# A change to a kernel

A Trainium2 kernel in Tile. Each change is traced through the code before it is run; then its result is given, and at the end why.

## The reference

~~~python
import jax, jax.numpy as jnp
from jax import lax
import numpy as np
D_MODEL = 1024
BATCH = 1
SEQ = 2048
DEPTH = 1
HEAD_DIM = 64
ATT_WIDTH = D_MODEL // 2
N_ATT_HEADS = ATT_WIDTH // HEAD_DIM
DIL_PATTERNS = ((128, 1), (512, 4), (2048, 16))
POOL_WIDTH = D_MODEL - ATT_WIDTH
POOL_WINDOWS = (2, 4, 8, 16)
N_POOL_GROUPS = len(POOL_WINDOWS)
POOL_GROUP_DIM = POOL_WIDTH // N_POOL_GROUPS
IN_WIDTH = 3 * ATT_WIDTH + POOL_WIDTH
MIX_WIDTH = ATT_WIDTH + POOL_WIDTH
D_FF = ((8 * D_MODEL // 3 + 127) // 128) * 128
CONV_WIDTH = 3
PLE_DIM = 256
EPS = 1e-6
kernel_name = "hybrid_dilated_attn_multiscale_pool_block"
def _rmsnorm(t, g):
    tf = t.astype(jnp.float32)
    inv = lax.rsqrt(jnp.mean(tf * tf, axis=-1, keepdims=True) + EPS)
    return (tf * inv * g.astype(jnp.float32)).astype(t.dtype)
def _alibi_slopes(n_heads):
    return jnp.exp2(-8.0 * (jnp.arange(n_heads, dtype=jnp.float32) + 1.0) / n_heads)
def _dilated_branch(q, k, v, slopes, window, dil):
    B, S, H, Dh = q.shape
    span = window // dil
    unit = span * dil
    Sp = -(-S // unit) * unit
    L = Sp // dil
    nb = L // span
    pad = ((0, 0), (0, Sp - S), (0, 0), (0, 0))
    def blocks(t):
        return jnp.pad(t, pad).reshape(B, nb, span, dil, H, Dh)
    def with_prev(t):
        prev = jnp.pad(t, ((0, 0), (1, 0), (0, 0), (0, 0), (0, 0), (0, 0)))[:, :nb]
        return jnp.concatenate([prev, t], axis=2)
    qb = blocks(q)
    kk = with_prev(blocks(k))
    vv = with_prev(blocks(v))
    s = jnp.einsum('bnqrhd,bnkrhd->bnrhqk', qb, kk,
                   preferred_element_type=jnp.float32)
    qi = jnp.arange(span)[:, None]
    kj = jnp.arange(2 * span)[None, :]
    diff = qi + span - kj
    blk = jnp.arange(nb)[:, None, None]
    valid = (diff >= 0) & (diff <= span) & (blk * span - span + kj[None] >= 0)
    dist = (diff * dil).astype(jnp.float32)
    s = s - slopes[:, None, None] * dist
    s = jnp.where(valid[:, None, None], s, -jnp.inf)
    m = jnp.max(s, axis=-1, keepdims=True)
    e = jnp.exp(s - m)
    den = jnp.sum(e, axis=-1)
    o = jnp.einsum('bnrhqk,bnkrhd->bnqrhd', e, vv.astype(jnp.float32))
    den_t = jnp.transpose(den, (0, 1, 4, 2, 3))
    m_t = jnp.transpose(m[..., 0], (0, 1, 4, 2, 3))
    o = o / den_t[..., None]
    o = o.reshape(B, Sp, H, Dh)[:, :S]
    return o, m_t.reshape(B, Sp, H)[:, :S], den_t.reshape(B, Sp, H)[:, :S]
def _dilated_attention(q, k, v, slopes):
    outs, maxes, dens = [], [], []
    for window, dil in DIL_PATTERNS:
        o, m, d = _dilated_branch(q, k, v, slopes, window, dil)
        outs.append(o)
        maxes.append(m)
        dens.append(d)
    o = jnp.stack(outs)
    m = jnp.stack(maxes)
    d = jnp.stack(dens)
    w = d * jnp.exp(m - jnp.max(m, axis=0, keepdims=True))
    w = w / jnp.sum(w, axis=0, keepdims=True)
    return jnp.sum(w[..., None] * o, axis=0)
def _multiscale_pool(u, pool_w, pool_scale):
    B, S, _ = u.shape
    ug = u.astype(jnp.float32).reshape(B, S, N_POOL_GROUPS, POOL_GROUP_DIM)
    cs0 = jnp.pad(jnp.cumsum(ug, axis=1), ((0, 0), (1, 0), (0, 0), (0, 0)))
    upper = cs0[:, 1:]
    t = jnp.arange(S)
    diffs = []
    for g, w in enumerate(POOL_WINDOWS):
        lower = jnp.pad(cs0[:, :, g], ((0, 0), (w - 1, 0), (0, 0)))[:, :S]
        count = jnp.minimum(t + 1, w).astype(jnp.float32)[None, :, None]
        diffs.append((upper[:, :, g] - lower) / count - ug[:, :, g])
    dlt = jnp.stack(diffs, axis=2).astype(u.dtype)
    y = jnp.einsum('bsgc,gce->bsge', dlt, pool_w)
    y = y * pool_scale.reshape(N_POOL_GROUPS, POOL_GROUP_DIM)
    return y.reshape(B, S, POOL_WIDTH)
def _shift(t, s):
    if s == 0:
        return t
    return jnp.pad(t, ((0, 0), (s, 0), (0, 0)))[:, :t.shape[1]]
def _causal_dwconv(t, w, b):
    y = b
    for kk in range(CONV_WIDTH):
        y = y + w[kk] * _shift(t, CONV_WIDTH - 1 - kk)
    return y
def setup_inputs(seed: int = 0) -> dict:
    key = jax.random.key(seed)
    ks = jax.random.split(key, 20)
    f32 = jnp.float32
    def nrm(k, shape, scale):
        return jax.random.normal(k, shape, f32) * scale
    return {
        "x": nrm(ks[0], (BATCH, SEQ, D_MODEL), 1.0),
        "p": nrm(ks[1], (DEPTH, BATCH, SEQ, PLE_DIM), 1.0),
        "ln_mix": 1.0 + nrm(ks[2], (DEPTH, D_MODEL), 0.02),
        "w_in": nrm(ks[3], (DEPTH, D_MODEL, IN_WIDTH), D_MODEL ** -0.5),
        "pool_w": nrm(ks[4], (DEPTH, N_POOL_GROUPS, POOL_GROUP_DIM, POOL_GROUP_DIM), POOL_GROUP_DIM ** -0.5),
        "pool_scale": 1.0 + nrm(ks[5], (DEPTH, POOL_WIDTH), 0.1),
        "w_out": nrm(ks[6], (DEPTH, MIX_WIDTH, D_MODEL), MIX_WIDTH ** -0.5),
        "ln_ffn": 1.0 + nrm(ks[7], (DEPTH, D_MODEL), 0.02),
        "w_up": nrm(ks[8], (DEPTH, D_MODEL, 2 * D_FF), D_MODEL ** -0.5),
        "conv_w": nrm(ks[9], (DEPTH, CONV_WIDTH, 2 * D_FF), CONV_WIDTH ** -0.5),
        "conv_b": nrm(ks[10], (DEPTH, 2 * D_FF), 0.02),
        "w_down": nrm(ks[11], (DEPTH, D_FF, D_MODEL), D_FF ** -0.5),
        "ln_ple": 1.0 + nrm(ks[12], (DEPTH, D_MODEL), 0.02),
        "w_ple_gate": nrm(ks[13], (DEPTH, D_MODEL, D_MODEL), D_MODEL ** -0.5),
        "w_ple": nrm(ks[14], (DEPTH, PLE_DIM, D_MODEL), PLE_DIM ** -0.5),
        "ln_final": 1.0 + nrm(ks[15], (D_MODEL,), 0.02),
    }
def reference(x, p, ln_mix, w_in, pool_w, pool_scale, w_out, ln_ffn, w_up, conv_w, conv_b,
              w_down, ln_ple, w_ple_gate, w_ple, ln_final):
    B, S, _ = x.shape
    slopes = _alibi_slopes(N_ATT_HEADS)
    h = x
    for i in range(DEPTH):
        hn = _rmsnorm(h, ln_mix[i])
        z = hn @ w_in[i]
        q = z[..., :ATT_WIDTH].reshape(B, S, N_ATT_HEADS, HEAD_DIM) * (HEAD_DIM ** -0.5)
        k = z[..., ATT_WIDTH:2 * ATT_WIDTH].reshape(B, S, N_ATT_HEADS, HEAD_DIM)
        v = z[..., 2 * ATT_WIDTH:3 * ATT_WIDTH].reshape(B, S, N_ATT_HEADS, HEAD_DIM)
        u = z[..., 3 * ATT_WIDTH:]
        att = _dilated_attention(q, k, v, slopes).reshape(B, S, ATT_WIDTH).astype(h.dtype)
        pool = _multiscale_pool(u, pool_w[i], pool_scale[i]).astype(h.dtype)
        h = h + jnp.concatenate([att, pool], axis=-1) @ w_out[i]
        hn = _rmsnorm(h, ln_ffn[i])
        up = _causal_dwconv(hn @ w_up[i], conv_w[i], conv_b[i])
        gate, val = jnp.split(up, 2, axis=-1)
        h = h + (jax.nn.silu(gate) * val) @ w_down[i]
        g = jax.nn.sigmoid(_rmsnorm(h, ln_ple[i]) @ w_ple_gate[i])
        h = h + g * (p[i] @ w_ple[i])
    return _rmsnorm(h, ln_final)
_drawn_inputs = setup_inputs
def setup_inputs(seed=0):
    import zlib
    import numpy as np
    out = dict(_drawn_inputs(seed))
    spreads = {}
    factors = {'ln_mix': 4.524, 'ln_ffn': 4.694, 'conv_b': 4.798, 'ln_ple': 8.0, 'ln_final': 2.861}
    for name, (base, spread) in spreads.items():
        noise = np.random.default_rng([zlib.crc32(name.encode()), seed]).standard_normal(out[name].shape)
        drawn = base * np.exp(spread * noise) if base else spread * noise
        out[name] = __import__('jax').numpy.asarray(drawn.astype(out[name].dtype))
    for name, factor in factors.items():
        out[name] = (out[name] * factor).astype(out[name].dtype)
    return out
~~~

## The kernel

This version passes the check below. Parts that the changes do not touch are left out, as marked.

~~~python
import itertools
import math
from contextlib import ExitStack
import concourse.bass as bass
import concourse.tile as tile
from concourse import mybir
from concourse.masks import make_identity
from concourse._compat import with_exitstack
F32 = mybir.dt.float32
F32R = mybir.dt.float32r
AF = mybir.ActivationFunctionType
ALU = mybir.AluOpType
PSUM = bass.MemoryType.PSUM
DRAM = bass.MemoryType.DRAM
P = 128
# ... lines 16 to 23 left out
CH = 512
# ... lines 25 to 44 left out
class Ticker:
    def __init__(self):
        self.todo = []
    def later(self, n, fn):
        self.todo.append([n, fn])
# ... lines 50 to 68 left out
def rms_scale(nc, g, st, acc, n=CH):
    nj = n // P
    accs = acc if isinstance(acc, list) else [acc]
    for j in range(nj):
        for i, a in enumerate(accs):
# ... lines 74 to 100 left out
def spread(nc, pool, g, bc, dgs, n=CH):
    nj = n // P
    for i, dg in enumerate(dgs):
# ... lines 104 to 136 left out
def phase_project(tc, g, xT, w_in, pool_w, rcnt):
    nc = tc.nc
    tk = g.ticker
    NZ, NV = 6, 3
    chunks = [(0, 256), (256, 256)] + [(t, CH) for t in range(CH, S, CH)]
    with ExitStack() as ctx:
# ... lines 143 to 166 left out
        def fetch(c, grp, k):
# ... lines 168 to 175 left out
            nc.sync.dma_start(raw, w_in[k * P : (k + 1) * P, grp * 512 : (grp + 1) * 512])
# ... lines 177 to 202 left out
                else:
                    xt = sb.tile([P, 4, CH], F32, tag="x", bufs=2, name=f"x{c}_{hf}")
                st.tiles.append(xt)
                m = 2 if c == 0 else 4
                for a in range(0, 4, m):
                    ka = slice(4 * hf + a, 4 * hf + a + m)
                    nc.sync.dma_start(xt[:, a : a + m, :n], xT[ka, :, t0 : t0 + n].rearrange("k p t -> p k t"))
                    if c == 0:
                        fetch_to(2 * hf + a // 2)
                st.xs += [xt[:, k, :] for k in range(4)]
            return st
        def square(st, k):
            if st.acc is None:
                st.acc = sb.tile([P, CH], F32, tag="acc", name="acc")
            eng = nc.gpsimd if st is first and k % 2 else None
            add_square(nc, sb, st.acc, st.xs[k][:, : st.n], k == 0, 1, zt if st is first else None, eng)
        def scale(st):
            st.pw = rms_scale(nc, g, psum1.tile([P, CH], F32, tag="st", name="st"), st.acc, st.n)
            st.dgs = spread_prep(nc, g, sb, st.pw, st.n)
        def spread_(st):
            st.inv = spread(nc, None, g, psum1.tile([P, CH], F32, tag="st", name="bc"), st.dgs, st.n)[:, : st.n]
        def norm_a(st, k):
            xk = st.xs[k][:, : st.n]
            if st.scaled:
                gain = g.vec[:, V_MIX + k : V_MIX + k + 1]
                nc.vector.scalar_tensor_tensor(xk, xk, gain, st.inv[:, : st.n], op0=ALU.mult, op1=ALU.mult)
            else:
                nc.vector.tensor_tensor(xk, xk, st.inv[:, : st.n], op=ALU.mult)
        def norm_b(st, k):
            hi = sb.tile([P, CH], F32R, tag="hnh", bufs=KD, name=f"hnh{k}")
            lo = sb.tile([P, CH], F32R, tag="hnl", bufs=KD, name=f"hnl{k}")
            n = st.n
            st.hn[k] = hi[:, :n], lo[:, :n]
            if st.scaled:
                nc.scalar.copy(hi, st.xs[k])
                st.low = lambda: nc.vector.tensor_tensor(lo, st.xs[k], fp(hi), op=ALU.subtract)
                return
            gain = g.vec[:, V_MIX + k : V_MIX + k + 1]
            nc.scalar.activation(hi[:, :n], st.xs[k][:, :n], AF.Copy, scale=gain)
            st.low = lambda: nc.vector.scalar_tensor_tensor(
                lo[:, :n], st.xs[k][:, :n], gain, fp(hi[:, :n]), op0=ALU.mult, op1=ALU.subtract
            )
        order = []
        for c, grps in enumerate(GROUPS):
            if c == 4:
                order += [(c, "x", m) for m in range(28)]
            order += [(c, grp, k) for grp in grps for k in range(KD)]
        wants = []
        for i, (c, grp, k) in enumerate(order):
            if grp == "x" and QUADS[k // HK][1][0] == "t":
                wants.append((i - 4 if k < 11 else i, c, grp, k))
            elif c == 0 or grp == 3:
                wants.append((i, c, grp, k))
        raws, fetched = {}, [0]
        def fetch_to(i):
            while fetched[0] < len(wants) and wants[fetched[0]][0] <= i:
                _, c, grp, k = wants[fetched[0]]
                raws[c, grp, k] = fetch(c, grp, k)
                fetched[0] += 1
        done = [0]
        def ahead(i):
            while done[0] < len(wants) and wants[done[0]][0] <= i:
                w, c, grp, k = wants[done[0]]
                done[0] += 1
                fetch_to(w)
                raw = raws.pop((c, grp, k))
                if grp == "x":
                    held[grp, k] = load_w(sb, raw, grp, k, "wu", 3, nc.gpsimd if QUADS[k // HK][1] == "t3" else nc.vector)
                    continue
                low = ACFG["low"][min(c, 2)][grp][k % 2]
                low = nc.vector if low else nc.gpsimd
                if grp < 3:
                    held[grp, k] = load_w(wres, raw, grp, k, f"w{grp}", HK if grp == 1 else KD, low)
                else:
                    held[grp, k] = load_w(sb, raw, grp, k, "wu", 3, low)
            fetch_to(i + ACFG["ld"] if i < 8 * 3 - ACFG["ld"] - ACFG["la"] - 1 else i + ACFG["lu"])
        sums = []
        def quad_sums(q):
            b = []
            def load():
# ... lines 283 to 289 stand in the diff
                o, x, y = ((b11, b12, b11), (b12, b22, b12), (b22, b22, b11), (b21, b21, b22))[n]
                nc.vector.tensor_tensor(o, x, y, op=ALU.subtract)
# ... lines 292 to 298 stand in the diff
            for n in range(4):
                sums[i0 * KD + step0 + n] = parts[1 + n]
        def emit_q(row, j, src):
            hi, lo = zpair("q", CH)
            nc.scalar.activation(hi, src, AF.Copy, scale=QSCALE)
            nc.vector.scalar_tensor_tensor(lo, src, QSCALE, fp(hi), op0=ALU.mult, op1=ALU.subtract)
            cs = slice(row * CH, (row + 1) * CH)
            rdma(nc, g.qh[j][:, cs], hi)
            rdma(nc, g.ql[j][:, cs], lo)
        def emit_k(row, j, src):
            hi, lo = (by_residue(z) for z in zpair("k", CH))
            pr = src.rearrange("p (j r) -> p r j", r=4)
            nc.scalar.copy(hi, pr)
            nc.vector.tensor_tensor(lo, pr, fp(hi), op=ALU.subtract)
            rdma(nc, residues(g.kk[j][:, 0], row * CH, CH), hi)
            rdma(nc, residues(g.kk[j][:, 1], row * CH, CH), lo)
        def pair(old, new):
            n = nbank[0]
            ta, tb = (n + 1, n + 2, "st", n - 3), (n - 2, n - 1, n, "py")
            A = [by_tag(t, "za") for t in ta]
            B = None
            rs, ops, temps = {}, {}, {}
            a11, a12, a21, a22 = old.xs[:HK], old.xs[HK:], new.xs[:HK], new.xs[HK:]
            s1 = [sb.tile([P, 15 + CH], F32, tag="u", bufs=3, name="s1")[:, :CH] for _ in range(3)]
            s1.append(sb.tile([P, CH], F32, tag="sq", bufs=1, name="s1"))
            quads = {"s1": s1, "s3": a11, "s4": a12, "s2": temps}
            def room(x):
                if x == 0:
                    two = [fp(sb.tile([P, H, 2, DH], F32R, tag="vt", bufs=NV, name="r").rearrange("p h a d -> p (h a d)")) for _ in range(2)]
                    return [two[j // 2][:, (j % 2) * CH : (j % 2 + 1) * CH] for j in range(4)]
                t = new.tiles[x - 2]
                return [t[:, j, :] for j in range(4)]
            def kept(j, x, src):
                if j == 0:
                    rs[x] = room(x)
                nc.scalar.copy(rs[x][j], src)
            def whole(j, x, src, emit, row):
                r = rs[x][j]
                nc.vector.tensor_tensor(r, r, src, op=ALU.add)
                emit(row, j, r)
            def normed_(k):
                norm_b(new, k)
                new.low()
            def sum_2(q):
                nc.vector.tensor_tensor(s1[q], a21[q], a22[q], op=ALU.add)
                t = temps[q] = sb.tile([P, 15 + CH], F32, tag=("sa", "sb")[q % 2], name="t")[:, :CH]
                nc.vector.tensor_tensor(t, s1[q], a11[q], op=ALU.subtract)
                nc.vector.tensor_tensor(a12[q], a12[q], t, op=ALU.subtract)
            def operand(m):
                x, q = divmod(m, HK)
                ah, al = (sb.tile([P, CH], F32R, tag="a" + z, bufs=3, name="a" + z) for z in "hl")
                split(nc, ah, al, quads[QUADS[x][0]][q], nc.vector)
                ops[m] = ah, al
            for m in range(28):
                x, q = divmod(m, HK)
                pa, wb, chain, starts = QUADS[x]
                ahead(step[0] + ACFG["la"])
                step[0] += 1
                if x == 1 and q == 0:
                    tk.flush()
                if not chain and starts and q == 0:
                    B = [by_tag(t, "zb") for t in tb]
                bank = A if chain else B
                if wb[0] == "t":
                    wh, wl = held.pop(("x", m))
                else:
                    wh, wl = held[int(wb[2]) - 1, q + HK * (wb[1] == "2")]
                if pa[0] == "a":
                    ah, al = (old if pa[1] == "1" else new).hn[q + HK * (pa[2] == "2")]
                else:
                    ah, al = ops.pop(m)
                for j in range(4):
                    js = slice(j * P, (j + 1) * P)
                    mm3(nc, bank[j], wh[:, js], wl[:, js], ah, al, starts and q == 0, q == HK - 1, not starts)
                tk.tick()
                if 2 <= m < 2 + HK:
                    sum_2(m - 2)
                    if m < 5:
                        operand(m + 6)
                if 4 <= m < 4 + HK:
# ... lines 379 to 386 stand in the diff
                        if x in (0, 2, 3):
                            f = lambda j=j, x=x, src=src: kept(j, x, src)
                        elif x == 6:
                            f = lambda j=j, src=src: emit_k(2, j, src)
                        else:
                            of, emit, row = {1: (0, emit_q, 2), 4: (3, emit_k, 3), 5: (2, emit_q, 3)}[x]
                            f = lambda j=j, src=src, of=of, emit=emit, row=row: whole(j, of, src, emit, row)
# ... lines 394 to 400 stand in the diff
            if k < 2:
                ahead(k)
            norm_b(cur, k)
            cur.low()
        step = [0]
        for c, (t0, n) in enumerate(chunks):
            cs = slice(t0, t0 + n)
            final = c == len(chunks) - 1
            if final:
                tags = pair(old, cur)
            nxt = last_ if c == 3 else None
# ... lines 412 to 418 stand in the diff
                else:
                    ps = [ring(f"z{c}_{grp}_{j}") for j in range(nt)]
                apart = final and grp == 2
                for k in range(KD if not apart else 0):
                    if gi == 0 and c == 0 and k < KD - ACFG["nk"]:
                        norm_b(cur, k + ACFG["nk"])
                        cur.low()
                    ahead(step[0] + ACFG["la"])
                    if step[0] in sums:
                        sums[step[0]]()
                    step[0] += 1
                    wh, wl = held[grp, k]
                    ah, al = cur.hn[k]
                    for j in range(nt):
                        js = slice(j * P, (j + 1) * P)
                        if grp == 2:
                            mm3(nc, ps[j], ah[:, js], al[:, js], wh, wl, k == 0, k == KD - 1)
                        else:
                            mm3(nc, ps[j][:, :n], wh[:, js], wl[:, js], ah, al, k == 0, k == KD - 1)
                    tk.tick()
                    if gi == 0 and k == (6 if c < 2 else 4) and c < 3:
                        nxt = loads(c + 1)
                    if c == 2 and gi == 0 and k == 6:
                        last_ = loads(4)
                    if gi == 1 and c < 2:
                        square(nxt, k)
                    if c == 2 and gi == 1:
                        if k < 4:
                            square(nxt, 2 * k)
                            square(nxt, 2 * k + 1)
                        if k == 5:
                            scale(nxt)
                        if k == 7:
                            spread_(nxt)
                    if c == 2 and gi == 2:
                        norm_a(nxt, k)
                        square(last_, k)
                    if c == 2 and gi == 3:
                        if k > 0:
                            nxt.low()
                        norm_b(nxt, k)
# ... lines 460 to 472 stand in the diff
                        norm_a(nxt, k)
                        if k > 0:
                            norm_b(nxt, k - 1)
                    if gi == 0 and c == 0:
                        if k < 4:
                            square(cur, 2 * k)
                            square(cur, 2 * k + 1)
                        if k == ACFG["sc"]:
                            scale(cur)
                        if k == KD - 1:
                            spread_(cur)
                            inv = nxt.xs[0][:, n : 2 * n]
                            nc.scalar.copy(inv, cur.inv)
                    if gi == 0 and 0 < c < 3 and k < 2:
                        cur.low()
                        if k == 0:
                            norm_b(cur, KD - 1)
                    if c == 0 and gi == 0 and k == 4:
                        raw = small("pw_raw")
                        nc.sync.dma_start(raw.rearrange("p (a b) -> p a b", a=4), pool_w)
                        split(nc, pw_h.rearrange("p a b -> p (a b)"), pw_l.rearrange("p a b -> p (a b)"), raw)
                        nc.sync.dma_start(rc, rcnt)
                unscaled = list(range(nt)) if c == 0 and grp != 2 else []
                def by_inv():
                    if unscaled:
                        pu = ps[unscaled.pop(0)][:, :n]
                        nc.vector.tensor_tensor(pu, pu, inv, op=ALU.mult)
                by_inv()
                for j in range(nt):
                    if apart:
                        for k in range(KD):
                            js = slice(j * P, (j + 1) * P)
                            ah, al = cur.hn[k]
                            mm3(nc, ps[j], ah[:, js], al[:, js], *held[grp, k], k == 0, k == KD - 1)
                            if k % 4 == 3:
                                tk.tick()
                    by_inv()
                    pj = ps[j][:, :n]
                    pr = pj.rearrange("p (j r) -> p r j", r=4)
                    if grp == 0:
                        hi, lo = zpair("q", n)
                        nc.scalar.activation(hi, pj, AF.Copy, scale=QSCALE)
                        nc.vector.scalar_tensor_tensor(lo, pj, QSCALE, fp(hi), op0=ALU.mult, op1=ALU.subtract)
                        rdma(nc, g.qh[j][:, cs], hi)
                        rdma(nc, g.ql[j][:, cs], lo)
                    elif grp == 1:
                        hi, lo = (by_residue(z) for z in zpair("k", n))
                        nc.scalar.copy(hi, pr)
                        nc.vector.tensor_tensor(lo, pr, fp(hi), op=ALU.subtract)
                        rdma(nc, residues(g.kk[j][:, 0], t0, n), hi)
                        rdma(nc, residues(g.kk[j][:, 1], t0, n), lo)
                    elif grp == 2:
                        vt = sb.tile([P, H, 2, DH], F32R, tag="vt", bufs=NV, name="vt")
                        pv = ps[j].rearrange("p (h d) -> p h d", h=H)
                        if c == 0:
                            sc = cur.pw[:, j : j + 1]
                            nc.scalar.activation(vt[:, :, 0, :], pv, AF.Copy, scale=sc)
                            nc.vector.scalar_tensor_tensor(
                                vt[:, :, 1, :], pv, sc, fp(vt[:, :, 0, :]), op0=ALU.mult, op1=ALU.subtract
                            )
                        else:
# ... lines 534 to 540 stand in the diff
                        pool_branch(nc, g, sb, psum1, c, j, pj, t0, n, tails[j], rc, pw_h, pw_l, zpair, final)
            old, cur = cur, nxt
        tk.flush()
def by_residue(t):
    return t.rearrange("p (r j) -> p r j", r=4)
def residues(t, t0, n):
    c, j0 = t0 // CH, t0 % CH // 4
    return t[:, c, :, j0 : j0 + n // 4]
def pool_branch(nc, g, sb, psum, c, q, ps, t0, n, tail, rc, pw_h, pw_l, zpair, final):
    HALO = 15
    w = WINDOWS[q]
    cs = slice(t0, t0 + n)
    u = sb.tile([P, HALO + CH], F32, tag="u", bufs=3, name="u")
    if c == 0:
        nc.gpsimd.memset(u[:, :HALO], 0.0)
    else:
        nc.gpsimd.tensor_copy(u[:, :HALO], tail)
    nc.scalar.copy(u[:, HALO : HALO + n], ps)
    if not final:
        nc.gpsimd.tensor_copy(tail, u[:, n : n + HALO])
    def means():
        cur, first, have, i = u, 0, 1, 0
        while have < w:
            nxt = sb.tile([P, HALO + CH], F32, tag=("sa", "sb")[i % 2], name="ws")
            first += have
            eng = nc.gpsimd if q in ACFG["pq"] and n == CH and have in ACFG["ph"] else nc.vector
            eng.tensor_tensor(
                nxt[:, first : HALO + n], cur[:, first : HALO + n], cur[:, first - have : HALO + n - have], op=ALU.add
            )
            cur, have, i = nxt, have * 2, i + 1
        dl = cur[:, HALO : HALO + n]
        uu = u[:, HALO : HALO + n]
        if c == 0:
            nc.vector.tensor_tensor(dl[:, :16], dl[:, :16], rc[:, q, :], op=ALU.mult)
            nc.vector.tensor_tensor(dl[:, :16], dl[:, :16], uu[:, :16], op=ALU.subtract)
            nc.vector.scalar_tensor_tensor(dl[:, 16:], dl[:, 16:], 1.0 / w, uu[:, 16:], op0=ALU.mult, op1=ALU.subtract)
        else:
            nc.vector.scalar_tensor_tensor(dl, dl, 1.0 / w, uu, op0=ALU.mult, op1=ALU.subtract)
        dh, dlo = zpair("d", n)
        nc.scalar.copy(dh, dl)
        def rest():
            nc.vector.tensor_tensor(dlo, dl, fp(dh), op=ALU.subtract)
            g.ticker.later(1 if final else ACFG["fi"], lambda: finish(dh, dlo))
        if final:
            rest()
        else:
            g.ticker.later(1, rest)
    def finish(dh, dlo):
        py = psum.tile([P, CH], F32, tag="py", name="py")[:, :n]
        mm3(nc, py, pw_h[:, q, :], pw_l[:, q, :], dh, dlo, True, True)
        sc = g.vec[:, V_PS + q : V_PS + q + 1]
        hi, lo = zpair("m", n)
        def emit():
            nc.scalar.activation(hi, py, AF.Copy, scale=sc)
            nc.vector.scalar_tensor_tensor(lo, py, sc, fp(hi), op0=ALU.mult, op1=ALU.subtract)
            nc.gpsimd.dma_start(fp(g.mh[4 + q][:, cs]), fp(hi))
            nc.gpsimd.dma_start(fp(g.ml[4 + q][:, cs]), fp(lo))
        g.ticker.later(1, emit)
    g.ticker.later(ACFG["ml"][1 if t0 >= CH else 0][q], means)
def tokens(t, n):
    return t[:, n // 4, :, 32 * (n % 4) : 32 * (n % 4) + 32]
def two_tiles(t, n):
    c, m = divmod(n, 4)
    if m:
        return t[:, c, :, 32 * m - 32 : 32 * m + 32].rearrange("p r (b j) -> p b r j", b=2)
    flat = t.rearrange("p c r j -> p (c r j)")
    a = (c - 1) * CH + 96
    return flat[:, a : a + 2 * 416].rearrange("p (b s j) -> p b s j", b=2, j=32)[:, :, 0:13:4, :]
def phase_attention(tc, g, mx, near_b, far_b):
    nc = tc.nc
    NS = H * NQ
    LAST = 4 * H - 2
    with ExitStack() as ctx:
        sb = ctx.enter_context(tc.tile_pool(name="b_sb", bufs=1, reuse_waits="tile"))
        ps_n = ctx.enter_context(tc.tile_pool(name="b_n", bufs=1, space=PSUM, reuse_waits="tile"))
        ps_f = ctx.enter_context(tc.tile_pool(name="b_f", bufs=2, space=PSUM, reuse_waits="tile"))
        ps_t = ctx.enter_context(tc.tile_pool(name="b_t", bufs=1, space=PSUM, reuse_waits="tile"))
        ps_o = ctx.enter_context(tc.tile_pool(name="b_o", bufs=2, space=PSUM, reuse_waits="tile"))
        heads, steps, groups, pairs = {}, {}, {}, {}
        def load_qk(h):
# ... lines 621 to 646 left out
        V_STEPS = {n: (("v3", "v1")[x], q) for x in range(2) for q, n in enumerate(((24, 28, 32, 36), (30, 34, 38, 42))[x])}
# ... lines 648 to 762 left out
        def copy_out(copy, gi, near):
# ... lines 764 to 768 left out
            sums.later(3, lambda: nc.gpsimd.tensor_tensor(dst[mine], dst[mine], t[mine], op=ALU.add))
# ... lines 770 to 809 left out
        def mix(s):
            for pr in range(NPAIR - 1):
# ... lines 812 to 820 left out
                for c in range(NCH):
                    quick = pr == NPAIR - 2
                    at = d - (12 + 4 * c if quick else 13 + 7 * c)
                    if at == 0:
                        mix_fetch(nc, g, mx, nc.sync, pr, pairs[pr], c)
                    if at == 6:
# ... lines 827 to 940 left out
def last_fetch(nc, ps, pt, c):
    sel = pt.sel[:, c].rearrange("p e d -> p (e d)")
    for x in range(2):
        for i, w in enumerate(pt.w[x]):
# ... lines 945 to 1012 left out
def phase_rest(tc, g, mxs, mx, last_pair, xT, pT, w_out, w_up, w_down, w_gate, w_ple, outT):
    nc = tc.nc
    tk = g.ticker
    NW = 5
    with ExitStack() as ctx:
# ... lines 1018 to 1123 left out
        def split_w(i, *names):
            if i >= len(turns):
                return
            if names[1:]:
# ... lines 1128 to 1130 left out
                for x, nm in enumerate(names):
# ... lines 1132 to 1222 left out
        def out_norm(c, acc):
# ... lines 1224 to 1227 left out
            tk.later(4, one)
        for c in range(NCH):
# ... lines 1230 to 1247 left out
            def part(grp, kk):
                for k in kk:
# ... lines 1250 to 1252 left out
                    tk.tick()
# ... lines 1254 to 1318 left out
            else:
# ... lines 1320 to 1325 left out
                for grp in range(2):
                    begin(grp)
                    if grp and early:
                        for q, names in enumerate(early):
# ... lines 1330 to 1352 left out
        def product(pst, p, i, w, first):
            wh, wl = W.pop((i, w))
            for k in range(HK):
                ksl = slice(k * P, (k + 1) * P)
                ah, al = A[p][k]
                for n, (x, y) in enumerate(((wh, ah), (wh, al), (wl, ah))):
# ... lines 1359 to 1361 left out
            tk.tick()
# ... lines 1363 to 1456 left out
        def down_sums(q):
# ... lines 1458 to 1463 left out
            def rest():
                b11, b12, b21, b22 = b
                for n, (o, x, y) in enumerate(((b11, b12, b11), (b12, b22, b12), (b22, b22, b11), (b21, b21, b22))):
# ... lines 1467 to 1469 left out
        with tc.manual_schedule(engines=set(EN.values())):
# ... lines 1471 to 1479 left out
            for i in range(len(turns) + 1):
# ... lines 1481 to 1503 left out
                def splits(slot):
                    if i == 0:
                        at = {4: (("b11", "t2"),), 5: (("t1", "t3"),), 6: (("b22", "b21"), ("t4",))}
                    else:
                        at = {2: (("b11", "t2"),), 4: (("t1", "t3"),), 6: (("b22", "b21"), ("t4",))}
                    for names in at.get(slot, ()):
# ... lines 1510 to 1641 left out
        for n, (half, x, q) in enumerate(order):
# ... lines 1643 to 1675 left out
            tk.tick()
# ... lines 1677 to 1693 left out
        tk.later(6, fin)
# ... lines 1695 to 1714 left out
        def norm3(i):
# ... lines 1716 to 1725 left out
            tk.later(2, rest)
        for i, (t0, n, off, row) in enumerate(pieces):
# ... lines 1728 to 1764 left out
            if i == 0:
                for grp in range(2):
                    gps = [bank("gp") for _ in range(4)]
                    for k in range(KD):
                        for j in range(4):
                            gate(k, 4 * grp + j, gps[j])
                        if k % 2:
                            tk.tick()
# ... lines 1773 to 1780 left out
            else:
                for j in range(KD):
# ... lines 1783 to 1787 left out
                    tk.tick()
# ... lines 1789 to 1791 left out
            def one(n=n, acc=acc, hs=hs, cs=cs, sqs=sqs, whole=whole):
                dgs = spread_prep(nc, g, sb, rms_scale(nc, g, bank2("st"), [acc] + sqs, n), n)
                tk.later(1, lambda: two_(n, dgs, hs, cs, whole))
            def two_(n, dgs, hs, cs, whole):
# ... lines 1796 to 1805 left out
                for j in range(KD):
                    tk.later(j // 2, lambda j=j: scaled(j))
            tk.later(1 if last else 2, one)
        tk.flush()
@with_exitstack
def tile_layer(ctx, tc, xT, pT, vec, w_in, pool_w, w_out, w_up, w_down, w_gate, w_ple, near_b, far_b, rcnt, outT, upto=9):
# ... lines 1812 to 1851 left out
    with tc.manual_schedule(engines={mybir.EngineType.PE}):
        with tc.manual_schedule(engines={EN[e] for e in ACFG["man"]}):
            phase_project(tc, g, xT, w_in, pool_w, rcnt)
# ... lines 1855 to 1863 left out
_INS = ["xT", "pT", "vec", "w_in", "pool_w", "w_out", "w_up", "w_down", "w_gate", "w_ple", "near_b", "far_b", "rcnt"]
def _layout(i):
# ... lines 1866 to 1887 left out
    return {
# ... lines 1889 to 1895 left out
        "w_in": c(np.asarray(i["w_in"])[0]),
# ... lines 1897 to 1922 left out
~~~

## The check

Each version is built for the chip and then run in the instruction-level simulator with its race detector on. The run must end, and the outputs must be finite and agree with the reference within bounds. A version can fail by a data race, a semaphore race, a deadlock, NaN or inf, wrong values, a read of memory that it has not written, or a refusal by the build. The simulator fills memory that was never written with NaN and refuses most reads of bytes that still belong to an earlier tile. Tile gives a tile its slot at its first write; tiles of one tag take their slots in the order in which the code first writes them, while other ready work may be reordered; a deadlock over slots is found when the kernel is built. The race detector takes semaphore waits and drains, with what follows from them, as order. Queue order serves between TensorE's matmuls and transposes, except in the row-tile case below; on another engine it does not order a compute instruction's write after an earlier compute instruction's read, whatever the distance. It also counts as data races, when nothing orders them, two engines on one PSUM bank and 32-partition quadrant, reads included; two matmuls from different row tiles of one tiling mode into one bank and quadrant; and two Pool instructions in which different Q7 cores both read or both write the same 16 partitions, the cores being counted from each operand's start partition. A wait on an engine's compute instruction covers its earlier compute instructions. Most reads of SBUF or PSUM bytes last written under another tensor's name are refused, padding included.

## Change 1, to the kernel above

~~~diff
--- before.py
+++ after.py
@@ -283,7 +283,7 @@
                 for k in (q, q + HK):
                     for x in range(2):
                         t = fp(sb.tile([P, CH], F32R, tag="ah" if x else "al", bufs=3, name="b"))
-                        nc.sync.dma_start(t, w_in[k * P : (k + 1) * P, x * CH : (x + 1) * CH])
+                        nc.gpsimd.dma_start(t, w_in[k * P : (k + 1) * P, x * CH : (x + 1) * CH])
                         b.append(t)
             def subtract(n):
                 b11, b12, b21, b22 = b
@@ -292,7 +292,7 @@
                 nc.gpsimd.dma_start(g.qd[q][("t1", "t3", "t2", "t4")[n]], o)
             return [load] + [lambda n=n: subtract(n) for n in range(4)]
         sums = {}
-        for q, (at, step0) in enumerate((((2, 1), 0), ((2, 2), 2), ((3, 0), 0), ((3, 1), 0))):
+        for q, (at, step0) in enumerate((((2, 0), 2), ((2, 1), 2), ((2, 2), 3), ((3, 0), 3))):
             parts = quad_sums(q)
             i0 = sum(len(x) for x in GROUPS[: at[0]]) + at[1]
             sums[i0 * KD + step0 - 4] = parts[0]
@@ -379,8 +379,8 @@
                     nc.vector.tensor_tensor(a11[m - 4], a11[m - 4], a21[m - 4], op=ALU.subtract)
                 if 8 <= m < 17 or 21 <= m < 25:
                     operand(m + 3)
-                if 8 <= m < 16:
-                    normed_(m - 8)
+                if 10 <= m < 18:
+                    normed_(m - 10)
                 if q == HK - 1:
                     for j in range(4):
                         src = bank[j]
@@ -394,7 +394,7 @@
                         if x == 6 and j == 0:
                             f()
                         else:
-                            tk.later(max(1, j if x == 6 else 1 + j), f)
+                            tk.later(max(1, j) if x == 6 else 1 + j // 2 if x in (1, 4, 5) else 1 + j, f)
             return [(n - 2, n - 1, n, n + 1), (n + 2, "st", n - 3, n - 2)]
         cur = first = loads(0)
         for k in range(ACFG["nk"]):
@@ -412,7 +412,7 @@
             for gi, grp in enumerate(GROUPS[c]):
                 if gi == 2 and c < 2:
                     tk.later(2, lambda st=nxt: scale(st))
-                    tk.later(5, lambda st=nxt: spread_(st))
+                    tk.later(7, lambda st=nxt: spread_(st))
                 nt = 4 if grp != 2 else n // P
                 if final:
                     ps = [by_tag(t, f"z{c}_{grp}_{j}") for j, t in enumerate(tags[gi])]
@@ -460,13 +460,12 @@
                     if c == 3 and gi == 0 and k == 0:
                         cur.low()
                     if c == 3 and gi == 0:
-                        if k == 1:
+                        if k == 3:
                             scale(nxt)
-                        if k == 3:
+                        if k == 7:
                             spread_(nxt)
-                        if k > 3:
-                            norm_a(nxt, 2 * k - 8)
-                            norm_a(nxt, 2 * k - 7)
+                    if c == 3 and gi == 1:
+                        norm_a(nxt, k // 2 + 4 * (k % 2))
                     if gi == 3 and c < 2:
                         if k > 1:
                             nxt.low()
@@ -534,7 +533,7 @@
                             nc.scalar.copy(vt[:, :, 0, :], pv)
                             nc.vector.tensor_tensor(vt[:, :, 1, :], pv, fp(vt[:, :, 0, :]), op=ALU.subtract)
                         for dst in (g.vn[t0 // P + j], g.vf[:, t0 // P + j]):
-                            (nc.gpsimd if final else nc.sync).dma_start(
+                            (nc.gpsimd if final or c < 2 else nc.sync).dma_start(
                                 fp(dst.rearrange("r j h a d -> j r (h a d)")), fp(vt.rearrange("p h a d -> p (h a d)"))
                             )
                     else:
~~~

### Trace

1. Hunks in order.
 - `quad_sums.load`: four loads of `w_in` blocks into tags `ah`/`al` (bufs=3) move from `nc.sync` to `nc.gpsimd`.
 - `sums` table: new step keys for the loads and the subtracts.
 - `pair`: `normed_` moves from m 8..15 to m 10..17. It reads `new.xs` and writes tags `hnh`/`hnl`.
 - `pair`: the delay for x in (1, 4, 5) becomes `1 + j // 2`. It touches zb/za banks and `rs`.
 - `spread_` for c<2: tick 5 becomes tick 7. PSUM tag `st`.
 - c == 3: `scale` at k 3, `spread_` at k 7, `norm_a` moved to gi 1.
 - The `vt` stores for c<2 move to `nc.gpsimd`.

2. Are the new loads legal on Pool? `t` is `fp(...)` of an F32R tile, and `w_in` is the kernel's weight input, loaded elsewhere by plain sync copies. The Trainium skill's DMA page ties transpose to HWDGE and allows plain copies, even casting ones, from GpSimd. Both ends are in SBUF or DRAM with a [128, 512] shape. Nothing is illegal.

3. Keys of `sums`. `pair` emits q and k for rows 2 and 3, and `tags` holds two lists, so chunks 3 and 4 have two groups each. The old entry (3, 1) confirms gi 1 exists. GROUPS itself is not printed. The gi == 3 branch at c == 2 implies four groups there. Let B be the first step of c == 2.
 - q0: load B-2, subtracts B+2..5.
 - q1: load B+6, subtracts B+10..13.
 - q2: load B+15, subtracts B+19..22.
 - q3: i0 adds 32, load B+31, subtracts B+35..38.

 No key repeats, so no entry is overwritten in the dictionary. Every key is below B+48, where `pair` starts, so all of them are reached by `if step[0] in sums`.

4. Can slots of `ah`/`al` deadlock? One load takes two tiles of each tag out of three slots. The second load therefore needs one slot held by the first. Load q1 at B+6 comes after subtract 3 of q0 at B+5, and that step's `nc.gpsimd.dma_start(g.qd...)` also comes earlier on Pool. Even if Pool keeps program order, the release waits only for earlier work. The same holds at 15 after 13 and at 31 after 22. The first `operand` comes at m = 2, after B+38. Whether left-out lines use these tags is not visible.

5. Are the differences written before being fetched? The `x` fetches run ahead by `la` plus `lu`, those of m = 8, 9 and 10 by 4 steps more. The last write of `g.qd` was at B+43 and is now at B+38, and each quad's writes move earlier: B+8 to B+2, B+18 to B+10, B+32 to B+19, B+40 to B+35. A fetch that followed its write before still follows it.

6. `normed_` at m 10..17: does anything overwrite `new.xs` first? `room(x)` for x = 2, 3 returns `new.tiles[x - 2]`, which is precisely the storage of `new.xs`.
 - x = 2 ends at m = 11 and registers `kept(j, 2)` with delay 1 + j after that iteration's tick, so they run at the ticks of m = 12, 13, 14, 15. xs[0..3] are normalised at m = 10, 11, 12, 13.
 - At m = 12 the tick comes before `normed_(2)`, but it writes xs[0], consumed at m = 10.
 - x = 3 ends at m = 15. Its copies come at m = 16..19 into xs[4..7], normalised at m = 14..17.

 Each overwrite trails its reader by two iterations, so the values survive. The tick body is left out; this takes delay n as the n-th tick, and an off-by-one towards earlier would still leave one iteration.

7. Are `new.hn` ready and their slots free? `operand` is called for 8..10 (m+6), 11..19 and 24..27 (m+3). The `hn` operands are therefore products 0, 1 and 5. Products 0 and 1 end at m = 7, before any `hnh` rewrite at m = 10. Product 5 begins at m = 20, and its `hn` are all written by m = 17. The lows follow at once through `new.low()`.

8. Other readers of `new.xs`: `sum_2` runs at m 2..5 and the a11 - a21 subtraction at m 4..7. Both precede the first overwrite at m = 12.

9. The shortened delays. `whole` adds onto `rs[x][j]`, so `kept` must come first.
 - x = 1: `rs[0]` is filled by the `tk.flush()` at m = 4, and `whole` runs at ticks m = 8, 8, 9, 9.
 - x = 4: `rs[3]` is filled at m = 16..19, and `whole` runs at 20, 20, 21, 21.
 - x = 5: `rs[2]` is filled at m = 12..15, and `whole` runs from 24.

 Each read of a bank still follows its q == 3 matmul and is only earlier than before, so a later matmul into that bank waits less. Two `emit` calls per tick take more `zpair` tiles, but in the same j order; their release is by stores that depend on nothing later.

10. `spread_` at tick 7 for c<2. It is registered at gi 2, which has eight ticks. The first use of `inv` is `norm_a(nxt, 0)` at gi 3, k 0, after its own tick. The ninth tick has passed, so `st.inv` exists. The bank `st` has no other printed user there; `finish` uses `py`.

11. c == 3. `last_` is squared in c 2 gi 2 with k 0..7, so `acc` is complete before `scale` at k 3. `spread_` at k 7 needs the `dgs` from k 3; no other `scale` or `spread_` call stands between. Does the new `norm_a` index cover every slice? k // 2 + 4 * (k % 2) gives 0, 4, 1, 5, 2, 6, 3, 7: all eight, once each. All come before `pair` reads `new.xs`.

12. `st` is now held by `inv` through gi 1. `pair` takes `st` as A[2] at m = 0. That matmul waits for `norm_a(nxt, 7)`, issued earlier and dependent only on earlier work. It can delay, not form a cycle.

13. `vt` stores on Pool at c<2: same access patterns as the already used `final` path, no PSUM operand. The later tile of tag `vt` waits for the store's release, and Tile supplies the semaphore whichever engine issues it. Pool's DMA waits on ScalarE and VectorE writes of that `vt`, which wait only for earlier work, such as the matmuls into `ps[j]` and earlier stores. No cycle appears. DRAM readers of `g.vn` and `g.vf` come in a later phase and are tracked the same way.

14. Weighing. Space, shapes and arithmetic do not change. The riskiest access is `kept` overwriting `new.tiles` while `normed_` runs two steps later than before; `if 10 <= m < 18` with `normed_(m - 10)` against delay `1 + j` from m = 11 and m = 15 closes it. The remaining risk lies in unseen tags and tables. The forecast is that the version passes.

Verdict before the run: it passes the check (chance of passing: 86 in 100).

### Result

The version passed the check.

## Why change 1 passed

A near version produced NaN or inf:

~~~text
NonfiniteError: qd0t4_406 has 65536 nan elements, 100%
~~~

From that version to this one:

~~~diff
--- before.py
+++ after.py
@@ -293,5 +293,5 @@
             return [load] + [lambda n=n: subtract(n) for n in range(4)]
         sums = {}
-        for q, (at, step0) in enumerate((((2, 0), 2), ((2, 1), 1), ((2, 2), 3), ((3, 0), 3))):
+        for q, (at, step0) in enumerate((((2, 0), 2), ((2, 1), 2), ((2, 2), 3), ((3, 0), 3))):
             parts = quad_sums(q)
             i0 = sum(len(x) for x in GROUPS[: at[0]]) + at[1]
~~~

The easiest place to break is the key arithmetic of `sums`: a dictionary holding one function per step, where a repeated key silently replaces the earlier one. Let B be the first step of c == 2. With `((2, 0), 2)`, the q = 0 subtracts take B+2 to B+5.

In the near version `((2, 1), 1)` puts the q = 1 load at 8 + 1 - 4, also B+5. `sums[i0 * KD + step0 - 4] = parts[0]` then overwrites `subtract(3)` of q = 0. That entry's store goes to `("t1", "t3", "t2", "t4")[3]`, so t4 of `g.qd[0]` is never written. The message names exactly it: `qd0t4_406`, 65536 NaN elements (128 x 512), 100%.

With `((2, 1), 2)` the load falls at B+6 and the subtracts at B+10 to B+13. The rest follow at B+15, B+19 to B+22, B+31 and B+35 to B+38. No key repeats, so all 20 functions run, before `pair` at B+48. The deciding rule, one function per key, comes from the code; the message confirms the missing write.

The kernel before the change was clear too: its first load was at B+4 and its first subtracts at B+8 to B+11.

On a chip. No chip run of this version is shown, and a pass in the simulator leaves that open.

The trace in hindsight. Step 3 decided it: it lists every key and finds none repeated, which is what separates this version from the near one; recounted, its numbers hold.
Step 10 is false in "no other printed user there": `scale` also allocates tag `st`, at delay 2 in the same group. It comes before `spread_` at delay 7, so the conclusion stands.
Steps 3 and 4 rest on the unprinted `GROUPS` and on left-out users of `ah`/`al`, step 5 on unprinted `ACFG` values, step 6 on the left-out tick body, and step 7 on the unprinted `QUADS`. The pass settles these for the simulator.

To carry over. When a change moves entries of a schedule kept as a dictionary from step to function, compute every key, loads at their negative offset included, and check that none coincides, since a later entry silently drops an earlier one and its DRAM write.
